# A change to a kernel

A Trainium2 kernel in Tile. Each change is traced through the code before it is run; then its result is given, and at the end why.

## The inputs

From the reference program:

~~~python
D_MODEL = 1024
BATCH = 1
SEQ = 512
DEPTH = 2
RW_HEADS = 8
RW_HEAD_DIM = 64
RW_WIDTH = RW_HEADS * RW_HEAD_DIM
RW_DECAY_LORA = 64
RW_ICLR_LORA = 64
RW_GATE_LORA = 128
RW_COLS = 3 * RW_WIDTH + RW_DECAY_LORA + RW_ICLR_LORA + RW_GATE_LORA
RW_GN_EPS = 64e-5
DA_HEADS = 4
DA_HEAD_DIM = 64
DA_WIDTH = DA_HEADS * 2 * DA_HEAD_DIM
DA_COLS = 3 * DA_WIDTH
DA_BLOCK = 128
GD_HEADS = 4
GD_HEAD_DIM = 128
GD_WIDTH = GD_HEADS * GD_HEAD_DIM
GD_CONV = 4
GD_CHUNK = 64
GD_COLS = 3 * GD_WIDTH + 2 * GD_HEADS + GD_WIDTH
N_BRANCH = 3
BRANCH_WIDTH = 512
GATE_COLS = N_BRANCH * D_MODEL
IN_COLS = RW_COLS + DA_COLS + GD_COLS + GATE_COLS
D_FF = 2816
ALPHA = (2.0 * DEPTH) ** 0.25
BETA = (8.0 * DEPTH) ** -0.25
kernel_name = "hybrid_rwkv7_diffattn_gdn_macaron_deepnorm"
F32 = jnp.float32
~~~

The reference program's inputs, by name, type and shape:

~~~text
x: float32 [1, 512, 1024]
ffn1_w_in: float32 [2, 1024, 5632]
ffn1_w_out: float32 [2, 2816, 1024]
ln1_g: float32 [2, 1024]
ln1_b: float32 [2, 1024]
mix_w_in: float32 [2, 1024, 8456]
rw_shift_mu: float32 [2, 1792]
rw_w0: float32 [2, 512]
rw_w_up: float32 [2, 64, 512]
rw_a0: float32 [2, 512]
rw_a_up: float32 [2, 64, 512]
rw_g_up: float32 [2, 128, 512]
rw_k_k: float32 [2, 512]
rw_k_a: float32 [2, 512]
rw_r_k: float32 [2, 8, 64]
rw_ln_g: float32 [2, 512]
rw_ln_b: float32 [2, 512]
da_lam_q1: float32 [2, 64]
da_lam_k1: float32 [2, 64]
da_lam_q2: float32 [2, 64]
da_lam_k2: float32 [2, 64]
da_norm_g: float32 [2, 128]
gd_conv_w: float32 [2, 4, 1536]
gd_a_log: float32 [2, 4]
gd_dt_bias: float32 [2, 4]
gd_norm_g: float32 [2, 128]
mix_w_branch: float32 [2, 3, 512, 1024]
mix_w_out: float32 [2, 1024, 1024]
ln2_g: float32 [2, 1024]
ln2_b: float32 [2, 1024]
ffn2_w_in: float32 [2, 1024, 5632]
ffn2_w_out: float32 [2, 2816, 1024]
ln3_g: float32 [2, 1024]
ln3_b: float32 [2, 1024]
~~~

## The kernel

This version passes the check below. Parts that the changes do not touch are left out, as marked.

~~~python
import math
from collections import deque
from contextlib import ExitStack
import concourse.bass as bass
import concourse.tile as tile
from concourse import mybir
from concourse._compat import with_exitstack
F32 = mybir.dt.float32
F32R = mybir.dt.float32r
I32 = mybir.dt.int32
ACTF = mybir.ActivationFunctionType
ALU = mybir.AluOpType
AX = mybir.AxisListType
D = 1024
T = 512
NT = T // 128
KD = D // 128
DEPTH = 2
DFF = 2816
NF = DFF // 128
RWW = 512
RW_COLS = 1792
# ... lines 23 to 25 left out
ALPHA = (2.0 * DEPTH) ** 0.25
LN_EPS = 1e-5
GN_EPS = 64e-5
GROUPS = [(0, 6), (6, 12), (12, 18), (18, 22)]
EARLY = 3
ORDER = []
for _c in "RDRDRRDGGDGG":
    _n = "RDG".index(_c)
    ORDER.append((_n, sum(n == _n for n, _ in ORDER)))
UNIT_COLS = [lambda h: [128 * c for c in (h, 4 + h, 8 + h)],
             lambda h: [DA0 + 128 * c for c in (h, 4 + h, 8 + h)],
             lambda h: [GD0 + 128 * c for c in (4 + h, h, 8 + h)] + [GD0 + 1544 + 128 * h]]
EWF = 3
AB = 1
AHEAD = 2
LOADED = 1
BLK = 8 * (16 * 128 + 16)
WIDTH = 4
CAP = 1300.0
PJB = 3
T2B = 50
WRB = 4
WPB = 3
class Queue:
    def __init__(self, eng, cost, est):
        self.eng, self.cost, self.est, self.t = eng, cost, est, 0.0
        self.last, self.inorder = None, False
    def __getattr__(self, op):
        f = getattr(self.eng, op)
        def call(*args, **kw):
            r = f(*args, **kw)
            self.est.log(self, op, args, kw)
            self.order(r.ins)
            return r
        return call
    def order(self, ins):
        if self.inorder and self.last is not None:
            self.est.tc.add_manual_dep(ins, self.last.name, mybir.DependencyInfo(
                mybir.DependencyClass.NoSync, mybir.DependencyReason.DATA), reason="order")
        self.last = ins
class Estimate:
    WAIT = 120.0
    def __init__(self, tc):
        nc = tc.nc
        self.tc = tc
        q = lambda eng, cost: Queue(eng, cost, self)
        self.nc, self.ready, self.stage = nc, {}, 0.0
        self.tensor = q(nc.tensor, self.c_pe)
        self.vector = q(nc.vector, lambda op, n, k: 70 + n * (0.52 if op in ("tensor_scalar", "tensor_copy") else 1.04))
        self.scalar = q(nc.scalar, self.c_act)
        self.gpsimd = q(nc.gpsimd, lambda op, n, k: 600 + 150 * n if k.get("op") == ALU.pow else 150 + 2.1 * n)
        self.sync = q(nc.sync, None)
        self.pe = self.tensor
        self.queues = (self.tensor, self.vector, self.scalar, self.gpsimd)
    @staticmethod
    def free(ap):
        n = 1
        for d in ap.shape[1:]:
            n *= d
        return n
    def c_pe(self, op, n, k):
        m = k["out"].shape[0]
        if op == "transpose":
            return 107
        if k["rhs"].dtype == F32R:
            return n / 2.4 / (1 if m > 32 else 4)
        return max(107, n / 0.6) / (1 if m > 64 else 1.7 if m > 32 else 2.7)
    def c_act(self, op, n, k):
        return 80 + n / 1.2 + (94 if any(hasattr(k.get(x), "tensor") for x in ("scale", "bias")) else 0)
# ... lines 95 to 111 left out
class Net:
    def __init__(self, ctx, tc, a):
# ... lines 114 to 117 left out
        pool = lambda name, bufs, **k: ctx.enter_context(tc.tile_pool(name=name, bufs=bufs, **k))
# ... lines 119 to 123 left out
        self.smp = pool("sm", 2)
        self.prm = pool("prm", 1)
        self.ps = pool("ps", 8 - PJB, space=bass.MemoryType.PSUM)
        self.consts()
    def t2(self, shape=(128, 512), dt=F32, name="t2"):
        return self.t2p.tile(list(shape), dt, tag="t2", name=name)
    def psum(self, shape=(128, 512), name="ps"):
        return self.ps.tile(list(shape), F32, tag="ps", name=name)
    def sm(self, n, name, bufs=None):
        return self.smp.tile([128, n], F32, tag=name, name=name, bufs=bufs)
    def m128(self, name):
        return self.smp.tile([128, 128], F32, tag="m", name=name, bufs=12)
    def mm(self, out, lhsT, rhs, **kw):
        return self.nc.tensor.matmul(out, lhsT, rhs, **kw)
    def tr(self, out, in_, ident):
        return self.nc.tensor.transpose(out, in_, ident)
    def consts(self):
        nc, c = self.nc, self.const
        P = 128
        self.ones = c.tile([P, P], F32, name="ones")
        nc.gpsimd.memset(self.ones, 1.0)
        self.ident = c.tile([P, P], F32, name="ident")
        nc.gpsimd.affine_select(out=self.ident, in_=self.ones, pattern=[[-1, P]], compare_op=ALU.is_equal,
                                fill=0.0, base=0, channel_multiplier=1)
        self.eps_t = {}
        self.wlast = None
    def more_consts(self):
        nc, c = self.nc, self.const
        P = 128
        def tri(name, sign, base):
            m = c.tile([P, P], F32, name=name)
            nc.gpsimd.affine_select(out=m, in_=self.ones, pattern=[[-sign, P]], compare_op=ALU.is_ge,
                                    fill=0.0, base=base, channel_multiplier=sign)
            return m
        self.m_gt = tri("m_gt", 1, -1)
        self.m_le = tri("m_le", -1, 0)
        self.r_gt, self.r_le = (c.tile([P, P], F32R, name=n) for n in ("r_gt", "r_le"))
        nc.gpsimd.tensor_copy(out=self.r_gt, in_=self.m_gt)
        nc.gpsimd.tensor_copy(out=self.r_le, in_=self.m_le)
        self.r_id = c.tile([P, P], F32R, name="r_id")
        nc.gpsimd.tensor_copy(out=self.r_id, in_=self.ident)
        self.neg = c.tile([P, 2, 2, P], F32R, name="neg")
# ... lines 166 to 169 left out
        def pair(name, src, r0):
            m = c.tile([P, P], F32, name=name)
            nc.gpsimd.tensor_copy(out=m, in_=src)
            nc.gpsimd.memset(m[r0:r0 + 64, 64 - r0:128 - r0], 0.0)
            return m
        self.b_gt = pair("b_gt", self.m_gt, 64)
        self.m3 = c.tile([P, 3, 64], F32, name="m3")
# ... lines 177 to 181 left out
        self.bd = c.tile([P, P], F32, name="bd")
# ... lines 183 to 185 left out
        b, nb = 16, P // 32
        self.lev = c.tile([P, P], F32, name="lev")
# ... lines 188 to 197 left out
        for _ in range(3):
# ... lines 199 to 203 left out
        self.ndist = c.tile([P, 512], F32, name="ndist")
# ... lines 205 to 208 left out
        self.mhalf = c.tile([P, 16], F32, name="mhalf")
        nc.gpsimd.memset(self.mhalf, -0.5)
    def bc(self, m, n):
        return m[:, None, :].to_broadcast([128, n, m.shape[-1]])
# ... lines 213 to 225 left out
    def w(self):
        self.ahead(AHEAD + 1)
        return self.ready.popleft()
    def ahead(self, n, split=True):
        while self.plan and len(self.ready) + len(self.raw) < n + LOADED:
            self.raw.append(self.load(*self.plan.popleft()))
        while split and self.raw and len(self.ready) < n:
            self.ready.append(self.parts(*self.raw.popleft()))
    def load(self, src, nk):
        raw = self.wrp.tile([128, 1024], F32, tag="wr", name="wr")[:, 0:nk * src.shape[1]]
        self.nc.sync.dma_start(out=raw.rearrange("p (k c) -> p k c", k=nk), in_=src.rearrange("(k p) c -> p k c", p=128))
        return raw, nk
    def parts(self, raw, nk, early=False):
        nc = self.nc
        n = raw.shape[-1]
        if n == 32 * KD:
            raw = raw.rearrange("p (k c) -> p k c", k=nk)[:, :, 0:8]
            w = self.wp.tile([128, 1024], F32R, tag="wh", name="wab")[:, 0:16 * KD].rearrange("p (k c) -> p k c", k=nk)
# ... lines 244 to 248 left out
        else:
            hi, lo = ([self.wp.tile([128, 1024], F32R, tag=t, name=t)[:, 0:n]] for t in ("wh", "wl"))
# ... lines 251 to 256 left out
    def plan_col(self, wd, c0):
        (self.plan if self.nearly >= EARLY else self.first).append((wd[:, c0:c0 + 128], 8))
        self.nearly += 1
    def plan_out(self, wd, k0, n):
        for half in range(2):
            for kp in range(0, n, 2):
                self.plan.append((wd[(k0 + kp) * 128:(k0 + kp + 2) * 128, 512 * half:512 * half + 512], 2))
    def plan_ffn(self, w_in, w_out):
        self.nearly = 0
        for g0, g1 in GROUPS:
            for j in range(g0, g1):
                self.plan_col(w_in, 128 * j)
                self.plan_col(w_in, DFF + 128 * j)
            self.plan_out(w_out, g0, g1 - g0)
# ... lines 271 to 286 left out
    def mm3(self, out, lh, rh, first, last):
        nc = self.nc
        self.mm(out, lh[0], rh[0], start=first, stop=False)
        self.mm(out, lh[0], rh[1], start=False, stop=False)
        self.mm(out, lh[1], rh[0], start=False, stop=last)
    def split(self, src, name):
        nc = self.nc
        hi = self.t2(dt=F32R, name=name + "h")
        lo = self.t2(dt=F32R, name=name + "l")
        nc.scalar.copy(out=hi, in_=src)
        nc.vector.tensor_tensor(out=lo, in0=src, in1=hi.bitcast(F32), op=ALU.subtract)
        return hi, lo
    HALF = (slice(0, 64), slice(64, 128))
    def halves(self, src, out, scale=1.0):
        nc = self.nc
        for h in range(2):
            a, b = self.HALF[h], self.HALF[1 - h]
            nc.scalar.activation(out=out[h][a], in_=src[a], func=ACTF.Copy, scale=scale)
            nc.vector.scalar_tensor_tensor(out=out[h][b], in0=src[a], scalar=scale, in1=out[h][a].bitcast(F32),
                                           op0=ALU.mult, op1=ALU.subtract)
        return out
    def twice(self, src, name):
        nc = self.nc
        hi = [self.t2(dt=F32R, name=name) for _ in range(2)]
        lo = self.t2(dt=F32R, name=name)
        for h in range(2):
            a, b = self.HALF[h], self.HALF[1 - h]
            nc.scalar.copy(out=hi[h][a], in_=src[a])
            nc.scalar.copy(out=hi[h][b], in_=src[a])
            nc.vector.tensor_tensor(out=lo[a], in0=src[a], in1=hi[h][a].bitcast(F32), op=ALU.subtract)
        return hi, lo
    def mm64(self, out, l, r, h, cl, cr):
        a = self.HALF[h]
        self.mm(out, l[h][:, cl], r[0][h][:, cr], start=True, stop=False)
        self.mm(out, l[h][a, cl], r[1][a, cr], start=False, stop=True)
    def load_lnp(self, g, b):
        t = []
        for s in (g, b):
            for j in range(2):
                r = self.t2(name="lnp")
                self.nc.sync.dma_start(out=r, in_=s[None, 512 * j:512 * j + 512].to_broadcast([128, 512]))
                t.append(r)
        return t
# ... lines 330 to 336 left out
        rs = self.sm(2, "lnrs")
# ... lines 338 to 352 left out
    def new_xT(self):
        self.xTh = self.xp.tile([128, KD, T], F32R, tag="xTh", name="xTh")
        self.xTl = self.xp.tile([128, KD, T], F32R, tag="xTl", name="xTl")
    def transpose_x(self, tt, xt):
        nc = self.nc
        for j in range(2):
            p = self.psum(name="xtp")
            for k in range(4):
                self.tr(p[:, 128 * k:128 * k + 128], xt[j][:, 128 * k:128 * k + 128], self.ident)
            pv = p.rearrange("p (k t) -> p k t", k=4)
            hi = self.xTh[:, 4 * j:4 * j + 4, 128 * tt:128 * tt + 128]
            lo = self.xTl[:, 4 * j:4 * j + 4, 128 * tt:128 * tt + 128]
            nc.scalar.copy(out=hi, in_=pv)
            nc.vector.tensor_tensor(out=lo, in0=pv, in1=hi.bitcast(F32), op=ALU.subtract)
    def proj(self, name="pj"):
        if self.early:
            return self.early.popleft()
        wc = self.w()
        p = self.ps.tile([128, 512], F32, tag="pj", name=name, bufs=PJB)
        for k in range(KD):
            self.mm3(p, (wc[0][k], wc[1][k]), (self.xTh[:, k, :], self.xTl[:, k, :]), k == 0, k == KD - 1)
            if k % 2:
                yield
        return p
    def early_w(self):
        self.ew = [self.parts(*self.load(*self.first.popleft()), early=True) for _ in range(min(EARLY, len(self.first)))]
    def early_proj(self, half):
        s = slice(256 * half, 256 * half + 256)
        for i, wc in enumerate(self.ew):
            if half == 0:
                self.early.append(self.ps.tile([128, 512], F32, tag="pj", name="pe", bufs=PJB))
            for k in range(KD):
                self.mm3(self.early[i][:, s], (wc[0][k], wc[1][k]), (self.xTh[:, k, s], self.xTl[:, k, s]),
                         k == 0, k == KD - 1)
            yield
    def early_all(self, ready):
        g = self.early_proj(0)
        for tt in (2, 3):
            next(g)
            self.transpose_x(tt, ready[tt])
        self.ahead(AHEAD)
        for h in (g, self.early_proj(1)):
            for _ in h:
                pass
        self.ew = []
    @staticmethod
    def last(gen):
        while True:
            try:
                next(gen)
            except StopIteration as e:
                return e.value
    def evict(self, ps, scale, acc, tt, half):
        nc = self.nc
        if acc[tt][half] is None:
            xs = self.t2(name="x")
            nc.sync.dma_start(out=xs, in_=self.res[128 * tt:128 * tt + 128, 512 * half:512 * half + 512])
            acc[tt][half] = xs
        xs = acc[tt][half]
        nc.vector.scalar_tensor_tensor(out=xs, in0=ps, scalar=scale, in1=xs, op0=ALU.mult, op1=ALU.add)
# ... lines 413 to 425 left out
    def last_w(self):
        self.ahead(2)
        w = [[self.ready.popleft() for _ in range(2)]]
        self.ahead(2, False)
        w.append([self.parts(*self.raw.popleft(), early=True) for _ in range(2)])
        return w
# ... lines 432 to 441 left out
        for tt in range(NT):
# ... lines 443 to 483 left out
        def load(tt):
            for j in range(2):
                self.nc.sync.dma_start(out=xt[tt][j], in_=x[128 * tt:128 * tt + 128, 512 * j:512 * j + 512])
# ... lines 487 to 492 left out
        for tt in (2, 3):
# ... lines 494 to 496 left out
        for _ in range(5):
            self.mm(p[:, 0:128], self.ident, self.ident, start=True, stop=True)
        for tt in range(2):
# ... lines 500 to 504 left out
    def params(self, l):
# ... lines 506 to 509 left out
        def put(name, ap):
            nonlocal r
            n = ap.shape[0]
            nc.sync.dma_start(out=rows[r:r + n, :], in_=ap)
            col[name] = r
            r += n
# ... lines 516 to 525 left out
        pt = self.prm.tile([128, 128], F32, tag="pt", name="pt")
        nc.vector.tensor_copy(out=pt, in_=p)
        P = {k: (lambda c0: (lambda j=0: pt[:, c0 + j:c0 + j + 1]))(c) for k, c in col.items()}
        dv = self.prm.tile([128, 32], F32, tag="dv", name="dv")
        dcol = {}
        n = 0
        def derive(name, src, cnt, s1, s2):
            nonlocal n
            c = col[src]
            nc.vector.tensor_scalar(out=dv[:, n:n + cnt], in0=pt[:, c:c + cnt], scalar1=s1, scalar2=s2,
                                    op0=ALU.mult, op1=ALU.add)
            P[name] = (lambda c0: (lambda j=0: dv[:, c0 + j:c0 + j + 1]))(n)
            n += cnt
# ... lines 539 to 552 left out
        self.lora = self.halves(lora, [self.prm.tile([128, RWW], F32R, tag=f"lora{e}", name="lora") for e in range(2)])
        self.gup = [self.prm.tile([128, RWW], F32R, tag=f"gup{e}", name="gup") for e in range(2)]
        nc.scalar.copy(out=self.gup[0], in_=gup)
# ... lines 556 to 560 left out
        ls = self.prm.tile([128, 3], F32, tag="ls", name="ls")
# ... lines 562 to 566 left out
        self.dtb = self.prm.tile([128, 4], F32, tag="dtb", name="dtb")
        self.nea = self.prm.tile([128, 4], F32, tag="nea", name="nea")
# ... lines 569 to 572 left out
    def inverse(self, Ls, whole):
        nc = self.nc
        n = len(Ls)
        r4 = lambda t: t.rearrange("p (n i) -> p n i", n=4)
# ... lines 577 to 582 left out
        B = self.t2((128, 2, 16, 16), name="LX")
# ... lines 584 to 593 left out
        for i in range(15):
            if i % 4 == 3:
                yield
            if i == 7:
                for L in Ls:
                    mLs.append(self.t2(name="imL"))
                    nc.gpsimd.tensor_tensor(out=r4(mLs[-1]), in0=r4(L), in1=self.bc(self.lev, 4), op=ALU.mult)
            m = 15 - i
            t = Tb[:, 0:m * (i + 1)].rearrange("p (a b) -> p a b", a=m)
            nc.vector.tensor_tensor(out=t, in0=Lb[:, i + 1:16, i:i + 1].to_broadcast([32 * n, m, i + 1]),
                                    in1=Xb[:, i:i + 1, 0:i + 1].to_broadcast([32 * n, m, i + 1]), op=ALU.mult)
            nc.vector.tensor_tensor(out=Xb[:, i + 1:16, 0:i + 1], in0=Xb[:, i + 1:16, 0:i + 1], in1=t, op=ALU.subtract)
        nc.sync.dma_start(out=diag(Xd), in_=Xb)
        yield
        X = [self.t2(name="iX") for _ in Ls]
        for e in range(n):
            nc.sync.dma_start(out=r4(X[e]), in_=full(Xd, e))
        yield
        Z = [self.t2(name="iZ") for _ in Ls]
        for e in range(n):
            nc.vector.transpose(out=Z[e], in_=X[e])
        for e in range(n):
            mL = mLs[e]
            p = self.psum(name="ip")
            for b in range(4):
                self.mm(blk(p, b), blk(mL, b), blk(Z[e], b), start=True, stop=True)
            nc.scalar.copy(out=mL, in_=p)
            yield
            pz = self.psum(name="ip")
# ... lines 623 to 625 left out
            nc.vector.transpose(out=X[e], in_=Z[e])
            yield
        for w, at in ((32, (0, 64)),) + (((64, (0,)),) if whole else ()):
            for e in range(n):
                L4, X4, Z4 = r4(Ls[e]), r4(X[e]), r4(Z[e])
                pt = self.t2((128, 4, w), name="ipt")
                ps = []
                for a in at:
                    p = self.psum((128, 4, w), name="ip")
                    for b in range(4):
                        self.mm(p[a:a + w, b, :], L4[a + w:a + 2 * w, b, a:a + w], Z4[a + w:a + 2 * w, b, a + w:a + 2 * w],
                                start=True, stop=True)
                    nc.scalar.copy(out=pt[a:a + w], in_=p[a:a + w])
                yield
                for a in at:
                    p = self.psum((128, 4, w), name="ip")
                    for b in range(4):
                        self.mm(p[a:a + w, b, :], X4[a:a + w, b, a:a + w], pt[a:a + w, b, :], start=True, stop=True)
                    nc.vector.tensor_scalar(out=Z4[a:a + w, :, a + w:a + 2 * w], in0=p[a:a + w], scalar1=-1.0,
                                            scalar2=None, op0=ALU.mult)
                if whole and w == 32:
                    p = self.psum((128, 4, w), name="ip")
                    for b in range(4):
                        self.mm(p[w:2 * w, b, :], pt[0:w, b, :], X4[0:w, b, 0:w], start=True, stop=True)
                    nc.scalar.activation(out=X4[w:2 * w, :, 0:w], in_=p[w:2 * w], func=ACTF.Copy, scale=-1.0)
                yield
        return Z
    def shift(self, p, j):
        nc = self.nc
        t = self.t2(name="sh")
        nc.scalar.activation(out=t, in_=p, func=ACTF.Identity, scale=self.P["omu"](j))
        nc.vector.scalar_tensor_tensor(out=t[:, 1:T], in0=p[:, 0:T - 1], scalar=self.P["mu"](j), in1=t[:, 1:T],
                                       op0=ALU.mult, op1=ALU.add)
        return t
    def rw_col(self, j):
        return self.shift((yield from self.proj()), j)
    def rw_lora(self):
        nc = self.nc
        t = yield from self.rw_col(12)
        nc.scalar.activation(out=t[0:64, :], in_=t[0:64, :], func=ACTF.Tanh)
        self.wdad = self.twice(t, "wdad")
        t = yield from self.rw_col(13)
        nc.scalar.activation(out=t, in_=t, func=ACTF.Tanh, scale=0.5)
        nc.vector.tensor_scalar(out=t, in0=t, scalar1=0.5, scalar2=0.5, op0=ALU.mult, op1=ALU.add)
        self.gd = self.split(t, "gd")
    def tok4(self, src, name):
        p = self.psum(name="tk")
        for tt in range(NT):
            self.tr(p[:, 128 * tt:128 * tt + 128], src[:, 128 * tt:128 * tt + 128], self.ident)
        t = self.t2((128, 4, 128), name=name)
        self.nc.scalar.copy(out=t.rearrange("p a b -> p (a b)"), in_=p)
        return t
    def rw_pair(self, j, r, k, v):
        nc, P, t2 = self.nc, self.P, self.t2
        TT = nc.vector.tensor_tensor
        STT = nc.vector.scalar_tensor_tensor
        cw = -math.exp(-0.5) / 2
        cs = slice(128 * j, 128 * j + 128)
        c8 = lambda t: t.rearrange("p (c i) -> p c i", c=8)
        hv = lambda t, h: t[:, 256 * h:256 * h + 256].rearrange("p (t i) -> p t i", t=2)
# ... lines 686 to 692 left out
        AR = quad("AR")
# ... lines 694 to 696 left out
        for tt in range(NT):
# ... lines 698 to 700 left out
        G = t2(name="G")
# ... lines 702 to 705 left out
        VU, KB = ([t2((128, 4, 128), name=n) for _ in range(2)] for n in ("VU", "KB"))
        p = self.psum((128, 4, 128), "pv2")
        for tt in range(NT):
# ... lines 709 to 717 left out
        E = lw
        nc.scalar.activation(out=E, in_=G, func=ACTF.Exp)
        nc.scalar.activation(out=G, in_=G, func=ACTF.Exp, scale=-1.0)
        Ef = self.sm(8, "Ef", bufs=4)
        nc.gpsimd.tensor_copy(out=Ef, in_=c8(E)[:, :, 63])
        n2 = self.sm(8, "n2", bufs=4)
        nn2 = self.sm(8, "nn2", bufs=4)
        nc.vector.tensor_reduce(out=n2, in_=c8(sq), axis=AX.X, op=ALU.add)
        nc.vector.tensor_scalar(out=n2, in0=n2, scalar1=1e-6, scalar2=None, op0=ALU.add)
        nc.vector.reciprocal(out=n2, in_=n2)
        nc.vector.tensor_scalar(out=nn2, in0=n2, scalar1=-1.0, scalar2=None, op0=ALU.mult)
        be = t2(name="be")
        for h in range(2):
            STT(out=hv(be, h), in0=hv(ta, h), scalar=1.0, in1=AR[h][:, :, 0, :], op0=ALU.add, op1=ALU.mult)
        STT(out=be, in0=be, scalar=0.5, in1=G, op0=ALU.mult, op1=ALU.mult)
        nc.scalar.activation(out=ta, in_=ta, func=ACTF.Identity, scale=P["hka"](j), bias=P["oka"](j))
        TT(out=k, in0=k, in1=ta, op=ALU.mult)
        STT(out=sq, in0=r, scalar=P["r_k"](j), in1=k, op0=ALU.mult, op1=ALU.mult)
        kap = k
        nc.gpsimd.tensor_tensor(out=kap, in0=k, in1=G, op=ALU.mult)
        for h in range(2):
            TT(out=c4(AR[h][:, :, 0, :])[:, :, :, 1:64], in0=c4(AR[h][:, :, 0, :])[:, :, :, 1:64],
               in1=c4(hv(E, h))[:, :, :, 0:63], op=ALU.mult)
            nc.gpsimd.tensor_tensor(out=AR[h][:, :, 1, :], in0=hv(r, h), in1=hv(E, h), op=ALU.mult)
        yield
        pb = self.psum(name="pb")
        self.mm(pb, self.bd, sq, start=True, stop=True)
        bv = v
        TT(out=bv, in0=v, in1=pb, op=ALU.mult)
        Z = []
        for e in range(2):
            rs = slice(64 * e, 64 * e + 64)
            p = self.psum((128, 4, 128), "pL")
            L = t2((128, 4, 128), name="L")
            for tt in range(NT):
                self.mm(p[:, tt, :], AR[tt // 2][rs, tt % 2, 0, :], be[rs, 128 * tt:128 * tt + 128], start=True, stop=True)
                STT(out=L[:, tt, :], in0=p[:, tt, :], scalar=n2[:, 2 * tt + e:2 * tt + e + 1], in1=self.b_gt,
                    op0=ALU.mult, op1=ALU.mult)
            Z.append(L.rearrange("p a b -> p (a b)"))
            yield
        inv = self.inverse(Z, False)
        next(inv)
        yield
        p = self.psum((128, 4, 128), "pk")
        for tt in range(NT):
            self.tr(p[:, tt, :], kap[:, 128 * tt:128 * tt + 128], self.ident)
        for q in range(2):
            qs = slice(64 * q, 64 * q + 64)
            nc.scalar.copy(out=KB[q][qs], in_=p[qs])
        p = self.psum((128, 4, 128), "pb")
        self.mm(p[64:128, 0, :], be[:, 0:64], self.ident, start=True, stop=True)
        for tt in range(1, NT):
            self.tr(p[:, tt, :], be[:, 128 * tt - 64:128 * tt + 64], self.ident)
        nc.scalar.copy(out=KB[0][64:128], in_=p[64:128])
        nc.scalar.copy(out=KB[1][0:64, 0:3], in_=p[0:64, 1:4])
        Z = yield from inv
        S = None
        Y = t2((128, 4, 128), name="Y")
        for tt in range(NT):
            h, tp = tt // 2, tt % 2
            M = t2((128, 2, 3, 64), name="M")
            for e in range(2):
                rs = slice(64 * e, 64 * e + 64)
                pM = self.psum((128, 3, 64), "pM")
                for q in range(2):
                    c = slice(128 * tt + 64 * q, 128 * tt + 64 * q + 64)
                    qs = slice(64 * q, 64 * q + 64)
                    os = slice(64 - 64 * q, 128 - 64 * q)
                    self.mm(pM[qs, 0:2 + q:1 + q, :], kap[rs, c], AR[h][rs, tp, :, qs], start=True, stop=True)
                    self.mm(pM[os, 1 + q, :], be[rs, c], AR[h][rs, tp, 1, qs], start=True, stop=True)
                TT(out=M[:, e], in0=pM, in1=self.m3, op=ALU.mult)
            yield
            R = self.smp.tile([128, 2, 2, 64], F32, tag="R", name="R", bufs=3)
            nb = nn2[:, 2 * tt:2 * tt + 2][:, :, None].to_broadcast([128, 2, 64])
            p = self.psum((128, 2, 64), "pMV")
            for e in range(2):
                for q in range(2):
                    qs = slice(64 * q, 64 * q + 64)
                    self.mm(p[qs, e, :], M[qs, e, 0, :], VU[q][qs, tt, 64 * e:64 * e + 64], start=True, stop=True)
            TT(out=R[:, :, 0, :], in0=p, in1=nb, op=ALU.mult)
            p = self.psum((128, 2, 64), "paT")
            self.tr(p.rearrange("p e i -> p (e i)"), AR[h][:, tp, 0, :], self.ident)
            TT(out=R[:, :, 1, :], in0=p, in1=nb, op=ALU.mult)
            yield
            p = self.psum((128, 128), "pW")
            for e in range(2):
                self.mm(p[64 * e:64 * e + 64, :], R[:, e, 1, :], Z[e][:, 128 * tt:128 * tt + 128], start=True, stop=True)
            W = self.m128("W")
            nc.scalar.copy(out=W, in_=p)
            yield
            Ss = []
            for q in range(2):
                c = 2 * tt + q
                qs = slice(64 * q, 64 * q + 64)
                os = slice(64 - 64 * q, 128 - 64 * q)
                Ss.append(S)
                pU = self.psum((128, 128), "pU")
                for e in range(2):
                    self.mm(pU[os, 64 * e:64 * e + 64], Z[e][:, 64 * c:64 * c + 64], R[:, e, 0, :],
                            start=e == 0, stop=c == 0, skip_group_check=True)
                if c > 0:
                    self.mm(pU[os, :], W[:, qs], S, start=False, stop=True, skip_group_check=True)
                nc.scalar.copy(out=VU[q][os, tt, :], in_=pU[os, :])
                yield
                if c < 7:
                    pS = self.psum((128, 128), "pS")
                    self.mm(pS, KB[q][:, tt, :], VU[q][:, tt, :], start=True, stop=True)
                    Sn = self.smp.tile([128, 128], F32, tag="S", name="S", bufs=8)
                    src = pS
                    if c > 0:
                        src = Sn
                        TT(out=Sn, in0=pS, in1=S, op=ALU.add)
                    S = Sn
                    STT(out=S, in0=src, scalar=Ef[:, c:c + 1], in1=self.bd, op0=ALU.mult, op1=ALU.mult)
                if q == 0:
                    yield
            pY = self.psum((128, 128), "pY")
            for q in range(2):
                qs = slice(64 * q, 64 * q + 64)
                for e in range(2):
                    self.mm(pY[qs, 64 * e:64 * e + 64], M[:, e, 1 + q, :], VU[q][:, tt, 64 * e:64 * e + 64],
                            start=e == 0, stop=Ss[q] is None, skip_group_check=True)
                if Ss[q] is not None:
                    self.mm(pY[qs, :], AR[h][:, tp, 1, qs], Ss[q], start=False, stop=True, skip_group_check=True)
            nc.scalar.copy(out=Y[:, tt, :], in_=pY)
        yield
        st = self.sm(16, "gn")
        Yg = Y.rearrange("p t (e i) -> p (t e) i", e=2)
        b64 = lambda t: t[:, :, None].to_broadcast([128, 8, 64])
        nc.vector.tensor_reduce(out=st[:, 0:8], in_=Yg, axis=AX.X, op=ALU.add)
        nc.vector.tensor_scalar(out=st[:, 0:8], in0=st[:, 0:8], scalar1=1.0 / 64, scalar2=None, op0=ALU.mult)
        TT(out=Yg, in0=Yg, in1=b64(st[:, 0:8]), op=ALU.subtract)
        sq = t2((128, 8, 64), name="ysq")
        nc.scalar.activation(out=sq, in_=Yg, func=ACTF.Square)
# ... lines 852 to 854 left out
        yield
        TT(out=Yg, in0=Yg, in1=b64(st[:, 8:16]), op=ALU.mult)
        yield
        p = self.psum(name="pyT")
        for tt in range(NT):
            self.tr(p[:, 128 * tt:128 * tt + 128], Y[:, tt, :], self.ident)
        pg = self.psum(name="pgl")
        self.mm3(pg, [t[:, cs] for t in self.gup], self.gd, True, True)
        y = t2(name="y")
        nc.scalar.activation(out=y, in_=p, func=ACTF.Identity, scale=P["ln_g"](j), bias=P["ln_b"](j))
        TT(out=y, in0=y, in1=bv, op=ALU.add)
        TT(out=y, in0=y, in1=pg, op=ALU.mult)
        self.ys[0][j] = y
    def gdn_ab(self):
        nc = self.nc
        w = self.w()
        p = self.ps.tile([128, 512], F32, tag="pj", name="pab", bufs=PJB)
        for k in range(KD):
            self.mm(p[0:16, :], w[k], self.xTh[:, k, :], start=k == 0, stop=False)
            self.mm(p[0:16, :], w[k], self.xTl[:, k, :], start=False, stop=k == KD - 1)
            if k % 4 == 3:
                yield
        ab = self.t2((128, 512), name="ab")[0:16]
        nc.scalar.copy(out=ab, in_=p[0:16])
        self.active.append([3, self.gdn_scalars(ab), 0.0])
    def gdn_scalars(self, ab):
# ... lines 881 to 883 left out
        for tt in range(NT):
# ... lines 885 to 888 left out
        sm = lambda n: self.prm.tile([128, 4, 4], F32, tag=n, name=n)
        V = nc.vector
# ... lines 891 to 910 left out
        gh = self.prm.tile([128, 4, 4], F32R, tag="gh", name="gh")
# ... lines 912 to 920 left out
        self.eG = self.prm.tile([128, 3, 16], F32, tag="eG", name="eG")
        nc.scalar.activation(out=self.eG, in_=p3, func=ACTF.Exp)
    def gdn_conv(self, ct):
        nc, P, t2 = self.nc, self.P, self.t2
        STT = nc.vector.scalar_tensor_tensor
# ... lines 926 to 933 left out
        STT(out=t, in0=t, scalar=1.0, in1=c, op0=ALU.add, op1=ALU.mult)
        return t
    def gdn_z(self):
        p = yield from self.proj("pz")
        sz = self.t2(name="sz")
        self.nc.scalar.activation(out=sz, in_=p, func=ACTF.Tanh, scale=0.5)
        self.nc.vector.scalar_tensor_tensor(out=sz, in0=sz, scalar=1.0, in1=p, op0=ALU.add, op1=ALU.mult)
        return sz
    def gdn_head(self, h, k, q, v, sz):
        nc, P, t2 = self.nc, self.P, self.t2
        TT = nc.vector.tensor_tensor
        STT = nc.vector.scalar_tensor_tensor
        KQ = [k, q]
# ... lines 947 to 962 left out
        TT(out=bs, in0=nrm[:, 0:4], in1=self.beta[:, :, h], op=ALU.mult)
        TT(out=bn2, in0=bs, in1=nrm[:, 0:4], op=ALU.mult)
        TT(out=kws, in0=bn2, in1=eG[:, 0, :], op=ALU.mult)
# ... lines 966 to 968 left out
        L = t2((128, 4, 128), name="gL")
        iT = t2((128, 4, 128), name="giT")
        for tp in range(2):
# ... lines 972 to 997 left out
        Z, = yield from self.inverse([L.rearrange("p a b -> p (a b)")], True)
        S = None
        O = t2((128, 4, 128), name="gO")
        for tt in range(NT):
            s = slice(128 * tt, 128 * tt + 128)
            z = Z[:, s]
            rv = self.m128("rv")
            nc.vector.tensor_scalar(out=rv, in0=Vt[:, tt, :], scalar1=bs[:, tt:tt + 1], scalar2=0.5,
                                    op0=ALU.mult, op1=ALU.mult)
            if tt > 0:
                rk = self.m128("rk")
                nc.vector.tensor_scalar(out=rk, in0=Kt[:, tt, :], scalar1=kws[:, tt:tt + 1], scalar2=-1.0,
                                        op0=ALU.mult, op1=ALU.mult)
                yield
                pw = self.psum((128, 128), "pgw")
                self.mm(pw, rk, z, start=True, stop=True)
                nw = self.m128("nw")
                nc.scalar.copy(out=nw, in_=pw)
            yield
            pv = self.psum((128, 128), "pv")
            self.mm(pv, z, rv, start=True, stop=tt == 0)
            if tt > 0:
                self.mm(pv, nw, S, start=False, stop=True)
            vn = self.m128("vn")
            nc.vector.tensor_copy(out=vn, in_=pv)
            if tt < NT - 1:
                kd = self.m128("kd")
                nc.vector.tensor_scalar(out=kd, in0=Kt[:, tt, :], scalar1=eG[:, 1, tt:tt + 1], scalar2=None, op0=ALU.mult)
            yield
            Sp = S
            if tt < NT - 1:
                pS = self.psum((128, 128), "pgS")
                self.mm(pS, kd, vn, start=True, stop=True)
                Sn = self.smp.tile([128, 128], F32, tag="S", name="gS", bufs=8)
                if tt > 0:
                    STT(out=Sn, in0=S, scalar=eG[:, 2, tt:tt + 1], in1=pS, op0=ALU.mult, op1=ALU.add)
                else:
                    nc.vector.tensor_copy(out=Sn, in_=pS)
                S = Sn
            o = O[:, tt, :]
            po = self.psum((128, 2, 128), "po")
            self.mm(po[:, 0, :], iT[:, tt, :], vn, start=True, stop=True)
            if tt > 0:
                self.mm(po[:, 1, :], KQ[1][:, s], Sp, start=True, stop=True)
                nc.scalar.activation(out=o, in_=po[:, 1, :], func=ACTF.Identity, scale=eG[:, 0, tt:tt + 1])
                TT(out=o, in0=o, in1=po[:, 0, :], op=ALU.add)
            else:
                nc.scalar.copy(out=o, in_=po[:, 0, :])
            sq = self.m128("gosq")
            nc.scalar.activation(out=sq, in_=o, func=ACTF.Square, scale=nqs[:, tt:tt + 1], accum_out=ss[:, tt:tt + 1])
        self.rsqrt(ss, ss, 1.0 / 128, 1e-6, 4)
        TT(out=ss, in0=ss, in1=nqs, op=ALU.mult)
        p = yield from self.norm_T(O, ss)
        y = t2(name="y")
        STT(out=y, in0=p, scalar=P["hgng"](), in1=sz, op0=ALU.mult, op1=ALU.mult)
        self.ys[2][h] = y
    def norm_T(self, O, rs):
        nc = self.nc
        for tt in range(NT):
            nc.vector.tensor_scalar(out=O[:, tt, :], in0=O[:, tt, :], scalar1=rs[:, tt:tt + 1], scalar2=None, op0=ALU.mult)
        yield
        p = self.psum(name="pyT")
        for tt in range(NT):
            self.tr(p[:, 128 * tt:128 * tt + 128], O[:, tt, :], self.ident)
        return p
    def da_col(self, ct):
        p = yield from self.proj()
        if ct < 4:
            return self.halves(p, [self.t2(dt=F32R, name="dq") for _ in range(2)], 2.0 ** (2 * ct - 1))
        if ct < 8:
            return self.twice(p, "dk")
        t = self.t2(name="dv")
        self.nc.scalar.copy(out=t, in_=p)
        return t
    def da_head(self, h, q, k, v):
        nc, P, t2 = self.nc, self.P, self.t2
        STT = nc.vector.scalar_tensor_tensor
        v = self.tok4(v, "dv")
        slope = 2.0 ** (-2 * (h + 1))
        O = t2((128, 4, 128), name="dO")
        rs = self.sm(4, "drs")
# ... lines 1079 to 1119 left out
    def merge(self, n, merged):
        nc = self.nc
        ys = self.prep(n)
        for dt in range(KD):
# ... lines 1124 to 1134 left out
            pb = self.ps.tile([128, 512], F32, tag="pj", name="pbr", bufs=PJB)
# ... lines 1136 to 1149 left out
    def prep(self, n):
        if n not in self.yps:
            self.finish(n)
            self.yps[n] = [self.split(self.ys[n][i], "ys") for i in range(4)]
        return self.yps[n]
    def main(self, merged):
        yield from self.rw_lora()
        for i, (n, h) in enumerate(ORDER):
            if i == AB:
                yield from self.gdn_ab()
            yield from self.unit(n, h)
        for n in range(3):
            yield from self.merge(n, merged)
# ... lines 1163 to 1177 left out
    def finish(self, n):
        while any(it[0] == n for it in self.active):
            self.pump(True)
    def pump(self, force=False):
        it = next((it for it in self.active if it[2] <= self.est.pe.t), None)
        if it is None:
# ... lines 1184 to 1193 left out
    def interleave(self, main):
        for _ in main:
            t = self.est.pe.t + CAP
            while self.est.pe.t < t and self.pump():
                pass
    def mix(self, l):
        self.active, self.ys, self.yps, merged = [], [{}, {}, {}], {}, []
        self.interleave(self.main(merged))
        acc = [[None, None] for _ in range(NT)]
        self.out_acc(merged[0:4], 0.5 / ALPHA, acc)
        self.out_last(merged[4:8], 0.5 / ALPHA, acc, self.a["ln2_g"][l], self.a["ln2_b"][l])
# ... lines 1205 to 1218 left out
_INS = ["x", "ffn1_w_in", "ffn1_w_out", "ln1_g", "ln1_b", "mix_w_in", "rw_shift_mu", "rw_w0", "rw_w_up", "rw_a0",
# ... lines 1220 to 1222 left out
def kernel(**inputs):
# ... lines 1224 to 1228 left out
    for name in _INS:
        v = _np.ascontiguousarray(inputs[name])
        arrays[f"in_{name}_dram"] = v
        aps[name] = nc.dram_tensor(f"in_{name}_dram", v.shape, mybir.dt.from_np(v.dtype), kind="ExternalInput").ap()
    out = nc.dram_tensor("out_0_dram", (1, T, D), F32, kind="ExternalOutput").ap()
# ... lines 1234 to 1238 left out
~~~

## The check

Each version is built for the chip and then run in the instruction-level simulator with its race detector on. The run must end, and the outputs must be finite and agree with the reference within bounds. A version can fail by a data race, a semaphore race, a deadlock, NaN or inf, wrong values, a read of memory that it has not written, or a refusal by the build. The simulator fills memory that was never written with NaN and refuses most reads of bytes that still belong to an earlier tile. Tile gives a tile its slot at its first write; tiles of one tag take their slots in the order in which the code first writes them, while other ready work may be reordered; a deadlock over slots is found when the kernel is built.

## Change 1, to the kernel above

~~~diff
--- before.py
+++ after.py
@@ -43,7 +43,7 @@
 WIDTH = 4
 CAP = 1300.0
 PJB = 3
-T2B = 50
+T2B = 52
 WRB = 4
 WPB = 3
 class Queue:
@@ -626,17 +626,19 @@
             nc.vector.transpose(out=X[e], in_=Z[e])
             yield
         for w, at in ((32, (0, 64)),) + (((64, (0,)),) if whole else ()):
+            pts = []
             for e in range(n):
-                L4, X4, Z4 = r4(Ls[e]), r4(X[e]), r4(Z[e])
-                pt = self.t2((128, 4, w), name="ipt")
-                ps = []
+                L4, Z4 = r4(Ls[e]), r4(Z[e])
+                pts.append(self.t2((128, 4, w), name="ipt"))
                 for a in at:
                     p = self.psum((128, 4, w), name="ip")
                     for b in range(4):
                         self.mm(p[a:a + w, b, :], L4[a + w:a + 2 * w, b, a:a + w], Z4[a + w:a + 2 * w, b, a + w:a + 2 * w],
                                 start=True, stop=True)
-                    nc.scalar.copy(out=pt[a:a + w], in_=p[a:a + w])
-                yield
+                    nc.scalar.copy(out=pts[e][a:a + w], in_=p[a:a + w])
+            yield
+            for e in range(n):
+                X4, Z4, pt = r4(X[e]), r4(Z[e]), pts[e]
                 for a in at:
                     p = self.psum((128, 4, w), name="ip")
                     for b in range(4):
@@ -648,7 +650,7 @@
                     for b in range(4):
                         self.mm(p[w:2 * w, b, :], pt[0:w, b, :], X4[0:w, b, 0:w], start=True, stop=True)
                     nc.scalar.activation(out=X4[w:2 * w, :, 0:w], in_=p[w:2 * w], func=ACTF.Copy, scale=-1.0)
-                yield
+            yield
         return Z
     def shift(self, p, j):
         nc = self.nc
@@ -744,18 +746,18 @@
         self.mm(pb, self.bd, sq, start=True, stop=True)
         bv = v
         TT(out=bv, in0=v, in1=pb, op=ALU.mult)
-        Z = []
+        Ls = [t2((128, 4, 128), name="L") for _ in range(2)]
+        ps = [self.psum((128, 4, 128), "pL") for _ in range(2)]
+        for tt in range(NT):
+            for e in range(2):
+                rs = slice(64 * e, 64 * e + 64)
+                self.mm(ps[e][:, tt, :], AR[tt // 2][rs, tt % 2, 0, :], be[rs, 128 * tt:128 * tt + 128], start=True, stop=True)
         for e in range(2):
-            rs = slice(64 * e, 64 * e + 64)
-            p = self.psum((128, 4, 128), "pL")
-            L = t2((128, 4, 128), name="L")
             for tt in range(NT):
-                self.mm(p[:, tt, :], AR[tt // 2][rs, tt % 2, 0, :], be[rs, 128 * tt:128 * tt + 128], start=True, stop=True)
-                STT(out=L[:, tt, :], in0=p[:, tt, :], scalar=n2[:, 2 * tt + e:2 * tt + e + 1], in1=self.b_gt,
+                STT(out=Ls[e][:, tt, :], in0=ps[e][:, tt, :], scalar=n2[:, 2 * tt + e:2 * tt + e + 1], in1=self.b_gt,
                     op0=ALU.mult, op1=ALU.mult)
-            Z.append(L.rearrange("p a b -> p (a b)"))
-            yield
-        inv = self.inverse(Z, False)
+        yield
+        inv = self.inverse([L.rearrange("p a b -> p (a b)") for L in Ls], False)
         next(inv)
         yield
         p = self.psum((128, 4, 128), "pk")
@@ -765,81 +767,98 @@
             qs = slice(64 * q, 64 * q + 64)
             nc.scalar.copy(out=KB[q][qs], in_=p[qs])
         p = self.psum((128, 4, 128), "pb")
-        self.mm(p[64:128, 0, :], be[:, 0:64], self.ident, start=True, stop=True)
         for tt in range(1, NT):
             self.tr(p[:, tt, :], be[:, 128 * tt - 64:128 * tt + 64], self.ident)
+        self.mm(p[64:128, 0, :], be[:, 0:64], self.ident, start=True, stop=True)
         nc.scalar.copy(out=KB[0][64:128], in_=p[64:128])
         nc.scalar.copy(out=KB[1][0:64, 0:3], in_=p[0:64, 1:4])
         Z = yield from inv
-        S = None
-        Y = t2((128, 4, 128), name="Y")
+        Ms = []
         for tt in range(NT):
             h, tp = tt // 2, tt % 2
-            M = t2((128, 2, 3, 64), name="M")
+            p = self.psum((128, 2, 3, 64), "pM")
             for e in range(2):
                 rs = slice(64 * e, 64 * e + 64)
-                pM = self.psum((128, 3, 64), "pM")
                 for q in range(2):
                     c = slice(128 * tt + 64 * q, 128 * tt + 64 * q + 64)
                     qs = slice(64 * q, 64 * q + 64)
                     os = slice(64 - 64 * q, 128 - 64 * q)
-                    self.mm(pM[qs, 0:2 + q:1 + q, :], kap[rs, c], AR[h][rs, tp, :, qs], start=True, stop=True)
-                    self.mm(pM[os, 1 + q, :], be[rs, c], AR[h][rs, tp, 1, qs], start=True, stop=True)
-                TT(out=M[:, e], in0=pM, in1=self.m3, op=ALU.mult)
-            yield
-            R = self.smp.tile([128, 2, 2, 64], F32, tag="R", name="R", bufs=3)
-            nb = nn2[:, 2 * tt:2 * tt + 2][:, :, None].to_broadcast([128, 2, 64])
-            p = self.psum((128, 2, 64), "pMV")
+                    self.mm(p[qs, e, 0:2 + q:1 + q, :], kap[rs, c], AR[h][rs, tp, :, qs], start=True, stop=True)
+                    self.mm(p[os, e, 1 + q, :], be[rs, c], AR[h][rs, tp, 1, qs], start=True, stop=True)
+            M = t2((128, 2, 3, 64), name="M")
+            TT(out=M, in0=p, in1=self.m3[:, None, :, :].to_broadcast([128, 2, 3, 64]), op=ALU.mult)
+            Ms.append(M)
+            if tt == 1:
+                yield
+        yield
+        nb = nn2[:, :, None].to_broadcast([128, 8, 64])
+        R = [t2((128, 4, 2, 64), name="R") for _ in range(2)]
+        R8 = [t.rearrange("p t e i -> p (t e) i") for t in R]
+        p = self.psum((128, 4, 2, 64), "pMV")
+        for tt in range(NT):
             for e in range(2):
                 for q in range(2):
                     qs = slice(64 * q, 64 * q + 64)
-                    self.mm(p[qs, e, :], M[qs, e, 0, :], VU[q][qs, tt, 64 * e:64 * e + 64], start=True, stop=True)
-            TT(out=R[:, :, 0, :], in0=p, in1=nb, op=ALU.mult)
-            p = self.psum((128, 2, 64), "paT")
-            self.tr(p.rearrange("p e i -> p (e i)"), AR[h][:, tp, 0, :], self.ident)
-            TT(out=R[:, :, 1, :], in0=p, in1=nb, op=ALU.mult)
-            yield
-            p = self.psum((128, 128), "pW")
+                    self.mm(p[qs, tt, e, :], Ms[tt][qs, e, 0, :], VU[q][qs, tt, 64 * e:64 * e + 64], start=True, stop=True)
+        TT(out=R8[0], in0=p.rearrange("p t e i -> p (t e) i"), in1=nb, op=ALU.mult)
+        yield
+        p = self.psum((128, 4, 128), "paT")
+        for tt in range(NT):
+            self.tr(p[:, tt, :], AR[tt // 2][:, tt % 2, 0, :], self.ident)
+        TT(out=R8[1], in0=p.rearrange("p t (e i) -> p (t e) i", e=2), in1=nb, op=ALU.mult)
+        W, U0 = t2((128, 4, 128), name="W"), t2((128, 4, 128), name="U0")
+        p = self.psum((128, 4, 128), "pW")
+        for tt in range(NT):
             for e in range(2):
-                self.mm(p[64 * e:64 * e + 64, :], R[:, e, 1, :], Z[e][:, 128 * tt:128 * tt + 128], start=True, stop=True)
-            W = self.m128("W")
-            nc.scalar.copy(out=W, in_=p)
-            yield
-            Ss = []
-            for q in range(2):
-                c = 2 * tt + q
-                qs = slice(64 * q, 64 * q + 64)
-                os = slice(64 - 64 * q, 128 - 64 * q)
-                Ss.append(S)
+                self.mm(p[64 * e:64 * e + 64, tt, :], R[1][:, tt, e, :], Z[e][:, 128 * tt:128 * tt + 128], start=True, stop=True)
+        for q in range(2):
+            nc.scalar.copy(out=W[:, :, 64 - 64 * q:128 - 64 * q], in_=p[:, :, 64 * q:64 * q + 64])
+        p = self.psum((128, 4, 128), "pU0")
+        for tt in range(NT):
+            for e in range(2):
+                for q in range(2):
+                    c = 2 * tt + q
+                    self.mm(p[64 - 64 * q:128 - 64 * q, tt, 64 * e:64 * e + 64], Z[e][:, 64 * c:64 * c + 64], R[0][:, tt, e, :],
+                            start=True, stop=True)
+        nc.scalar.copy(out=U0, in_=p)
+        yield
+        Sh = [t2((128, 4, 128), name="S") for _ in range(2)]
+        Ss = [None]
+        for c in range(8):
+            tt, q = c // 2, c % 2
+            os = slice(64 - 64 * q, 128 - 64 * q)
+            S = Ss[c]
+            if c > 0:
                 pU = self.psum((128, 128), "pU")
-                for e in range(2):
-                    self.mm(pU[os, 64 * e:64 * e + 64], Z[e][:, 64 * c:64 * c + 64], R[:, e, 0, :],
-                            start=e == 0, stop=c == 0, skip_group_check=True)
+                self.mm(pU, W[:, tt, :], S, start=True, stop=True)
+                TT(out=VU[q][os, tt, :], in0=pU[os, :], in1=U0[os, tt, :], op=ALU.add)
+            else:
+                nc.scalar.copy(out=VU[q][os, tt, :], in_=U0[os, tt, :])
+            yield
+            if c < 7:
+                pS = self.psum((128, 128), "pS")
+                self.mm(pS, KB[q][:, tt, :], VU[q][:, tt, :], start=True, stop=True)
+                Sn = Sh[c // 4][:, c % 4, :]
+                src = pS
                 if c > 0:
-                    self.mm(pU[os, :], W[:, qs], S, start=False, stop=True, skip_group_check=True)
-                nc.scalar.copy(out=VU[q][os, tt, :], in_=pU[os, :])
+                    src = Sn
+                    TT(out=Sn, in0=pS, in1=S, op=ALU.add)
+                STT(out=Sn, in0=src, scalar=Ef[:, c:c + 1], in1=self.bd, op0=ALU.mult, op1=ALU.mult)
+                Ss.append(Sn)
                 yield
-                if c < 7:
-                    pS = self.psum((128, 128), "pS")
-                    self.mm(pS, KB[q][:, tt, :], VU[q][:, tt, :], start=True, stop=True)
-                    Sn = self.smp.tile([128, 128], F32, tag="S", name="S", bufs=8)
-                    src = pS
-                    if c > 0:
-                        src = Sn
-                        TT(out=Sn, in0=pS, in1=S, op=ALU.add)
-                    S = Sn
-                    STT(out=S, in0=src, scalar=Ef[:, c:c + 1], in1=self.bd, op0=ALU.mult, op1=ALU.mult)
-                if q == 0:
-                    yield
-            pY = self.psum((128, 128), "pY")
+        Y = t2((128, 4, 128), name="Y")
+        pY = self.psum((128, 4, 128), "pY")
+        for tt in range(NT):
+            h, tp = tt // 2, tt % 2
             for q in range(2):
                 qs = slice(64 * q, 64 * q + 64)
+                S = Ss[2 * tt + q]
                 for e in range(2):
-                    self.mm(pY[qs, 64 * e:64 * e + 64], M[:, e, 1 + q, :], VU[q][:, tt, 64 * e:64 * e + 64],
-                            start=e == 0, stop=Ss[q] is None, skip_group_check=True)
-                if Ss[q] is not None:
-                    self.mm(pY[qs, :], AR[h][:, tp, 1, qs], Ss[q], start=False, stop=True, skip_group_check=True)
-            nc.scalar.copy(out=Y[:, tt, :], in_=pY)
+                    self.mm(pY[qs, tt, 64 * e:64 * e + 64], Ms[tt][:, e, 1 + q, :], VU[q][:, tt, 64 * e:64 * e + 64],
+                            start=e == 0, stop=S is None, skip_group_check=True)
+                if S is not None:
+                    self.mm(pY[qs, tt, :], AR[h][:, tp, 1, qs], S, start=False, stop=True, skip_group_check=True)
+        nc.scalar.copy(out=Y, in_=pY)
         yield
         st = self.sm(16, "gn")
         Yg = Y.rearrange("p t (e i) -> p (t e) i", e=2)
@@ -1028,7 +1047,7 @@
             if tt < NT - 1:
                 pS = self.psum((128, 128), "pgS")
                 self.mm(pS, kd, vn, start=True, stop=True)
-                Sn = self.smp.tile([128, 128], F32, tag="S", name="gS", bufs=8)
+                Sn = self.smp.tile([128, 128], F32, tag="S", name="gS", bufs=4)
                 if tt > 0:
                     STT(out=Sn, in0=S, scalar=eG[:, 2, tt:tt + 1], in1=pS, op0=ALU.mult, op1=ALU.add)
                 else:
~~~

### Trace

1. The hunks, in order.
- `T2B` 50 to 52: two more slots of tag `t2`.
- `inverse`: the merge level is split into two `e` loops; `pts` keeps both `ipt` tiles live.
- `rw_pair`, `pL`: two `ps` tiles, matmuls interleaved over `e`, one `yield`.
- `pb` tile: the matmul into `p[64:128, 0, :]` moves after the three transposes.
- `pM`: one PSUM tile `(128, 2, 3, 64)` per `tt` for both `e`, formerly one `(128, 3, 64)` tile per `e`; four `M` tiles are kept in `Ms`.
- `pMV`, `paT`, `pW`, `pU0`: one bank each for all four `tt`; `R`, `W`, `U0` become `t2` tiles; `W` is stored with halves swapped.
- State loop over `c`: `pU` is one matmul plus an add; `S` lives in `Sh`.
- `pY`: one bank for all `tt`.
- `gdn_head`: tag `S` drops from 8 slots to 4.

2. Space. Two `t2` slots of 512 × 4 B add 4096 B per partition. Tag `R` goes: 2·2·64·4 = 1024 B × 3 = 3072 B. Tag `S` loses 4 × 512 B = 2048 B. The net change is −1024 B, so SBUF does not grow. `pM` takes 384 × 4 = 1536 B; `pMV`, `paT`, `pW`, `pU0` and `pY` take 2048 B each, one bank. Tag `ps` has 8 − 3 = 5 slots, and `pL` holds two, both drained before the `yield`.

3. `inverse`. Does hoisting the first products read stale data? For w = 32 they read `L4[a+32:a+64, b, a:a+32]` and `Z4[a+32:a+64, b, a+32:a+64]` of their own `e`. The second loop writes `Z4[a:a+32, :, a+32:a+64]` of its own `e` only. No value crosses between e = 0 and e = 1. Each `a` still gets its own PSUM tile, so operand rows 32 and 96 write different banks. Reads of `pt[a:a+w]` follow the copy into `pts[e][a:a+w]`.

4. `pL`. The matmuls alternate: tt = 0 issues e = 0 (operands at partitions 0:64, into `ps[0][:, 0, :]`), then e = 1 (partitions 64:128, into `ps[1][:, 0, :]`), through tt = 3. The two row tiles write two live tiles, hence two banks. This interleave is clean.

5. `pb`. The transposes write columns 128:512 on all partitions; the matmul writes columns 0:128 of partitions 64:128. Each stands alone, and `start=True` clears bits, not data. The copies read `p[64:128]` (all four blocks written) and `p[0:64, 1:4]` (transposes only). All four instructions read `be` across 128 partitions, so they share one row tile. Order does not matter here.

6. `pM`. Does the merged tile put two row tiles into one bank and quadrant? The Trainium skill, TensorE page, states that the row tile follows the partition where the operands start in SBUF, and that matmuls on different row groups run concurrently. Trip tt = 0, with K = 64:
- e = 0, q = 0: rows 0:64, `p[0:64, 0, 0:2, :]`, columns 0:128; then `p[64:128, 0, 1, :]`, columns 64:128.
- e = 0, q = 1: rows 0:64, `p[64:128, 0, 0:3:2, :]`, columns 0:64 and 128:192; then `p[0:64, 0, 2, :]`, columns 128:192.
- e = 1, q = 0: `kap[64:128, c]`, rows 64:128, `p[0:64, 1, 0:2, :]`, columns 192:320.

The fourth matmul comes from row tile 0 and writes quadrants 0 and 1. The fifth comes from row tile 64 and writes quadrants 0 and 1 of the same bank. They are neighbours in the TensorE stream.

7. What orders them? The columns are disjoint, so there is no data dependency. `Queue.order` adds at most `NoSync` edges, and only while `inorder` is set; such edges fix issue order only. No `yield`, no read of `p` and no wait lies between; the `TT(out=M, ...)` comes after all eight. Tile gives two TensorE writes queue order only, which does not suffice across row tiles. The Trainium skill, PSUM page, states that different row tiles may not access one bank together, that software must synchronise them, and that such a pair of one tiling mode in one bank and quadrant raises the collision error. Program-order start and completion does not prevent overlap in flight. The removed line `pM = self.psum((128, 3, 64), "pM")` sat inside the `e` loop and gave each row tile its own bank. The conflict recurs for tt = 1, 2, 3 and every `j`, under any reordering, since both row tiles write both partition halves.

8. `pM` values. Blocks 0, 1, 2 are written on both partition halves for each `e`, and the `m3` broadcast adds one stride-0 dimension. The arithmetic equals the old form.

9. `pMV`. q = 0 uses rows 0:64 into partitions 0:64; q = 1 uses rows 64:128 into partitions 64:128. The row tiles share a bank but never a quadrant. The reads `VU[q][qs, tt]` are the V halves, written in lines left out and not touched by the later `VU[q][os]` writes. `nb` index `(t e)` equals `2*tt + e`, as `nn2[:, 2*tt:2*tt+2]` gave.

10. `pW`, `pU0` and the swap. All operands span 128 partitions, one row tile. For q = 0 the copy puts `p` columns 0:64 into `W` columns 64:128. `mm(pU, W[:, tt, :], S)` maps `W` column m to partition m, so `pU[64:128]` is chunk q = 0, which is `os` for q = 0. For q = 1, `os` = 0:64 holds old columns 64:128. `pU0` writes partition range `os` for each `q`, all columns, so `U0` is fully written. The add has one PSUM input and one SBUF input, which is legal.

11. State loop. c = 0 copies `U0[64:128, 0]` and writes `Sh[0][:, 0]`. c = 4 reads `Ss[4]` = `Sh[0][:, 3]` and writes `Sh[1][:, 0]`. c = 6 writes `Sh[1][:, 2]` = `Ss[7]`; c = 7 reads it. `Sh[1][:, 3]` is never read.

12. `pY`. For tt = 1, q = 0, `start=True` at e = 0 clears the bits of quadrants 0 and 1; tt = 0 is finished there and keeps its data. e = 1 overwrites on clear bits, then the `S` matmul accumulates on columns 128:256. Operands span 128 partitions. The groups stay sequential per half.

13. Slots. Each `gdn_head` allocates three `gS` tiles, two live at once. The number of concurrent heads is set in `unit` and `pump`, which are left out. `rw_pair` holds more `t2` tiles together (four `M`, two `R`, `W`, `U0`, two `Sh`) against two added slots; that total cannot be formed from the printed lines.

14. Weighing. A slot deadlock on `t2` or `S` would come first, at build, but is only possible and rests on omitted lines. The `pM` bank conflict of steps 6 and 7 follows from printed lines on every schedule, at the first `rw_pair`. The other new accesses close. The forecast is a data race: TensorE writes from row tiles 0 and 64 into one bank and quadrant of `pM`, with nothing ordering them.

Verdict before the run: it fails with a data race (chance of passing: 14 in 100).

### Result

The version failed with a data race.

~~~text
PsumBankConflict: PSUM bank conflict (core 0): PE WRITE(pM_3972) and the earlier PE WRITE(pM_3972) both use PSUM bank 4, partitions 0-31, and nothing orders them: the earlier instruction is PE instruction #2312 and engine PE is only synchronized with PE instructions through #2296. PSUM collision: two Tensor Engine matmuls from different row tiles (stationary operands at SBUF partitions 0 and 64, tiling mode 64x64) write the same PSUM bank quadrant (partitions 0-63 and 0-63) without ordering. The PE array runs different row tiles of one tiling mode concurrently; on trn2 this is NRT error 1004 (PSUM_COLLISION) at 4 or more fp32 columns per matmul and silently wrong sums at 1-2 columns.
Prior Instruction I-3976 :  PE Matmult out=[dt.float32@pM_3972_set+128:[[384, 64], [1, 64]]] in=[dt.float32@AR_3108_set+192:[[512, 64], [1, 64]], dt.float32@be_3205_set+64:[[512, 64], [1, 64]]] start_tensor_calc=True stop_tensor_calc=True tile_size=(64, 64) tile_position=(0, 0) 
Current Instruction I-3977 :  PE Matmult out=[dt.float32@pM_3972_set+192:[[384, 64], [1, 128]]] in=[dt.float32@AR_3108_set+32768:[[512, 64], [128, 2], [1, 64]], dt.float32@sh_3027_set+32768:[[512, 64], [1, 64]]] start_tensor_calc=True stop_tensor_calc=True tile_size=(64, 64) tile_position=(64, 0) 
~~~

## Trying a fix

Steps 6 and 7 found this. In `pM_3972`, I-3976 (PE #2312, tile position (0, 0), offset 128) is the last `e = 0` matmul; I-3977 (position (64, 0), offset 192) is the first for `e = 1`. Each row tile needs its own bank.

~~~diff
--- before.py
+++ after.py
@@ -777,15 +777,15 @@
         for tt in range(NT):
             h, tp = tt // 2, tt % 2
-            p = self.psum((128, 2, 3, 64), "pM")
+            M = t2((128, 2, 3, 64), name="M")
             for e in range(2):
                 rs = slice(64 * e, 64 * e + 64)
+                p = self.psum((128, 3, 64), "pM")
                 for q in range(2):
                     c = slice(128 * tt + 64 * q, 128 * tt + 64 * q + 64)
                     qs = slice(64 * q, 64 * q + 64)
                     os = slice(64 - 64 * q, 128 - 64 * q)
-                    self.mm(p[qs, e, 0:2 + q:1 + q, :], kap[rs, c], AR[h][rs, tp, :, qs], start=True, stop=True)
-                    self.mm(p[os, e, 1 + q, :], be[rs, c], AR[h][rs, tp, 1, qs], start=True, stop=True)
-            M = t2((128, 2, 3, 64), name="M")
-            TT(out=M, in0=p, in1=self.m3[:, None, :, :].to_broadcast([128, 2, 3, 64]), op=ALU.mult)
+                    self.mm(p[qs, 0:2 + q:1 + q, :], kap[rs, c], AR[h][rs, tp, :, qs], start=True, stop=True)
+                    self.mm(p[os, 1 + q, :], be[rs, c], AR[h][rs, tp, 1, qs], start=True, stop=True)
+                TT(out=M[:, e], in0=p, in1=self.m3, op=ALU.mult)
             Ms.append(M)
             if tt == 1:
~~~

Each `pM` tile now takes four matmuls of one row tile, and its slot is reused only after the multiply has read it. `pMV` mixes row tiles too, but in disjoint quadrants, as before. SBUF is unchanged; eight short-lived `pM` tiles pass through five `ps` slots. The failing version had already built, so its slots were enough; a shifted interleaving could still upset `t2`, and later values were not checked. Chance of passing: 88 in 100.

The patched version passed the check.

The pass confirms that one `pM` tile per `e` cures the fault; the patched version was not run on a chip. It gives up the one-tile `pM` and its single multiply, and keeps `Ms` and the other batching. The cause's "Each row tile needs its own bank" is too strong: `pMV` still puts two row tiles into one bank, in disjoint quadrants, and passed.

## Why change 1 failed

The rule comes from the Trainium skill, PSUM page: TensorE writes from different row tiles of one tiling mode into one bank and quadrant collide unless software synchronises them, and disjoint columns do not help. Before the change, one `pM` tile per `e` kept the row tiles in separate banks, or made the later one wait for the multiply that frees the slot.

A chip would be harmed too: these writes are 64 and 128 fp32 columns wide, past the width at which the page measured the collision error (not run on a chip).

The trace in hindsight. Steps 6 and 7 decided it, and their column ranges hold.

Step 13's slot doubt is settled for this code: the failing version built, and the patched version passed with `T2B = 52`, `bufs=4` and four `M` tiles. The recurrence for tt = 1, 2, 3 was not run, since the check stopped at the first pair. "Under any reordering" in step 7 and "on every schedule" in step 14 say more than the printed lines show: a wait that TensorE takes for other work between the two groups could order a pair by chance.

Step 9 closed `pMV` on disjoint quadrants, and the patched version keeps that bank sharing. The PSUM page measured row-tile collisions per bank and quadrant but quotes the vendor's row-tile rule per bank, so the chip case stays open.

To carry over. When PSUM tiles are merged across a loop index, check whether that index also sets the operands' start partition. If it does, matmuls from different row tiles of one tiling mode that write one bank and quadrant need separate tiles, a wait or an explicit drain, even on disjoint columns.
